# A change to a kernel

A Trainium2 kernel in raw Bass. Each change is traced through the code before it is run; then its result is given, and at the end why.

## The inputs

From the reference program:

~~~python
D_MODEL = 2048
BATCH = 1
SEQ = 256
DEPTH = 1
N_MIXERS = 3
D_FF = 4 * D_MODEL
D_PLE = 256
NORM_EPS = 1e-6
LN_EPS = 1e-5
NEG = -1e30
NSA_HEADS = 16
NSA_KV_HEADS = 4
NSA_HPG = NSA_HEADS // NSA_KV_HEADS
NSA_HEAD_DIM = D_MODEL // NSA_HEADS
NSA_CMP_LEN = 32
NSA_CMP_STRIDE = 16
NSA_CMP_HIDDEN = NSA_HEAD_DIM
NSA_SEL_LEN = 64
NSA_SEL_TOPK = 16
NSA_SEL_LOCAL = 2
NSA_WINDOW = 512
NSA_Q_BLOCK = 32
NSA_FORCE = 1e9
NSA_IN_WIDTH = NSA_HEADS * NSA_HEAD_DIM + 6 * NSA_KV_HEADS * NSA_HEAD_DIM + 3 * NSA_HEADS
CONV_WIDTH = 31
CONV_INNER = D_MODEL
GLA_HEADS = 4
GLA_DK = D_MODEL // 2 // GLA_HEADS
GLA_DV = D_MODEL // GLA_HEADS
GLA_GATE_RANK = 16
GLA_GATE_NORM = 16.0
GLA_CHUNK = 64
GLA_IN_WIDTH = 2 * GLA_HEADS * GLA_DK + 2 * GLA_HEADS * GLA_DV + GLA_GATE_RANK
MIX_WIDTH = D_MODEL
BLOCK = 128
EPS = 1e-6
SWA_HEADS = 16
SWA_KV_HEADS = 2
SWA_HEAD_DIM = 64
SWA_GROUP = SWA_HEADS // SWA_KV_HEADS
WINDOW = 128
REL_BUCKETS = 32
REL_MAX_DIST = 128
MLA_HEADS = 8
def setup_inputs(seed=0):
    out = dict(first_inputs(seed))
    for name, value in second_inputs(seed + 1).items():
        if name != "x":
            out[name + "_2"] = value
    return out
def setup_inputs(seed=0):
    import zlib
    import numpy as np
    out = dict(_drawn_inputs(seed))
    spreads = {}
    factors = {'norm_mix': 8.0,
     'norm_ffn': 3.435,
     'norm_ple': 200.0,
     'norm_final': 2.675,
     'nsa_cmp_pos_k': 8.0,
     'nsa_cmp_pos_v': 8.0,
     'b_mod_2': 3.643,
     'attn_norm_g_2': 8.0,
     'swa_sinks_2': 26.67,
     'rel_bias_2': 3.228,
     'mla_q_norm_g_2': 8.0,
     'mla_kv_norm_g_2': 8.0,
     'mlp_norm_g_2': 6.149,
     'final_norm_g_2': 21.9}
    for name, (base, spread) in spreads.items():
        noise = np.random.default_rng([zlib.crc32(name.encode()), seed]).standard_normal(out[name].shape)
        drawn = base * np.exp(spread * noise) if base else spread * noise
        out[name] = __import__('jax').numpy.asarray(drawn.astype(out[name].dtype))
    for name, factor in factors.items():
        out[name] = (out[name] * factor).astype(out[name].dtype)
    return out
~~~

## The kernel

This version passes the check below. Parts that the changes do not touch are left out, as marked.

~~~python
from contextlib import ExitStack, contextmanager
import concourse.bass as bass
from concourse import mybir
import numpy as np
F32 = mybir.dt.float32
F32R = mybir.dt.float32r
BF16 = mybir.dt.bfloat16
ALU = mybir.AluOpType
ACT = mybir.ActivationFunctionType
AX = mybir.AxisListType
P = 128
S = 256
D = 2048
T = S // P
KC = D // P
BANKS = KC // 2
NW = 512
NG = D // NW
# ... lines 19 to 22 left out
NSA_HEADS, NSA_G, DH = 16, 4, 128
HPG = NSA_HEADS // NSA_G
CMP_LEN, CMP_STRIDE = 32, 16
N_CMP = (S - CMP_LEN) // CMP_STRIDE + 1
CPAD = 32
SWA_HEADS, SWA_KV, SWA_D, WINDOW, BUCKETS = 16, 2, 64, 128, 32
MLA_HEADS, Q_RANK, KV_RANK, NOPE, ROPE, VD = 8, 384, 128, 128, 64, 128
QK = NOPE + ROPE
GT = 3 * P
SLOTS = 4
# ... lines 33 to 35 left out
PARTS = 4
ROWS = P // PARTS
class Counts:
    def __init__(self):
        self.n, self.reg, self.per = {}, None, {}
    def at(self, sem, ahead=0):
        v = self.n.get(sem, 0) + ahead
        return self.reg * self.per[sem] + v if self.reg is not None and self.per.get(sem) else v
    def next(self, sem, k=1):
        self.n[sem] = self.n.get(sem, 0) + k
        return self.at(sem)
@contextmanager
def loop(engine, counts, trips, per):
    before = dict(counts.n)
    with engine.Fori(0, trips) as i:
        counts.reg, counts.per = i, per
        yield i
    counts.reg, counts.per = None, {}
# ... lines 54 to 57 left out
def program(nc, a):
    with ExitStack() as ctx:
        base = (nc.sbuf_base + 63) // 64 * 64
        cursor = [base]
        def place(name, shape, dt=F32, at=None):
            size = int(np.prod(shape[1:])) * (2 if dt == BF16 else 4)
            where = cursor[0] if at is None else at
            if at is None:
                cursor[0] += (size + 31) // 32 * 32
            assert where + size <= nc.sbuf_usable_end, (name, where + size)
            return nc.alloc_sbuf_tensor_at(name, shape, dt, offset=where)
# ... lines 69 to 76 left out
        xs = place("xs", [P, KC, 2, S], F32R)
# ... lines 78 to 80 left out
        summed = place("summed", [P, 4, S], at=work + 4096)
# ... lines 82 to 84 left out
        gsum = place("gsum", [3 * NSA_HEADS, 2, S], at=work + 5120)
        csig = place("csig", [P, NSA_G, N_CMP], at=work + 3584)
        hsum = place("hsum", [P, P], at=work + 7168)
        M = area(24576)
        G = area(16384)
# ... lines 90 to 95 stand in the diff
        vcmp = place("vcmp", [P, NSA_HEADS, DH], at=G)
        cprob = place("cprob", [P, T, NSA_HEADS, CPAD], at=G + 8192)
        cprobT = place("cprobT", [P, NSA_G, S], at=G + 12288)
        crows = place("crows", [P, 2, 2 * S], at=G + 12288)
        pin = place("pin", [P, 2, 2, S], F32R, at=G)
        hidden = place("hidden", [P, KC, 2, S], F32R, at=U)
        heads = place("heads", [P, 32, S], at=U)
        vtok = place("vtok", [P, 2, T, NW], at=U + 32768)
        xn = place("xn", [P, T, D], at=U)
        vrow = place("vrow", [P, 5, P], at=U + 32768)
        gainrow = place("gainrow", [P, D], at=U + 16384)
        embed = place("embed", [P, T, D], at=U + 24576)
# ... lines 108 to 127 left out
        ident = place("ident", [P, P])
# ... lines 129 to 131 left out
        vcol = place("vcol", [P, 2 * P + CMP_LEN + PARTS * KC])
# ... lines 133 to 138 left out
        sumsq = place("sumsq", [P, T, 4])
        norm = place("norm", [P, 3, 4])
# ... lines 141 to 143 left out
        eps = place("eps", [P, 2])
        sumsq2 = place("sumsq2", [P, T, 4])
        COL = dict(mix=0, ffn=16, ple=32, attn=48, mlp=64, q=80, kv=83, b=P, k=P + 96, v=2 * P, c=2 * P + CMP_LEN)
# ... lines 147 to 150 left out
        ps = ctx.enter_context(nc.psum_tensor("ps", [P, 8, 512], F32))
# ... lines 152 to 154 left out
        def sem(name):
            return ctx.enter_context(nc.semaphore(name))
        landed = [sem(f"landed{i}") for i in range(SLOTS)]
        upper_ready, lower_ready, step_used = sem("upper_ready"), sem("lower_ready"), sem("step_used")
        direct_used = sem("direct_used")
        half_copied, evacuated = sem("half_copied"), sem("evacuated")
# ... lines 161 to 174 stand in the diff
        mod_cols = sem("mod_cols")
# ... lines 176 to 181 left out
        gate_half, gate_sum, gate_turned, gate_ready = sem("gate_half"), sem("gate_sum"), sem("gate_turned"), sem("gate_ready")
# ... lines 183 to 193 left out
        act_step, dve_step, pool_step = sem("act_step"), sem("dve_step"), sem("pool_step")
        stored = sem("stored")
        def chunks(w):
            return w.rearrange("(k p) n -> p k n", p=P)
        w_in, w_out = chunks(a["nsa_w_in"][0]), chunks(a["nsa_w_out"][0])
# ... lines 199 to 209 left out
        HALVES = [(0, 2 * NW), (2 * NW, 2 * NW)]
# ... lines 211 to 229 left out
        def _(sp):
# ... lines 231 to 254 left out
            def mods_of(u):
                return (slice(u % KC * P, (u % KC + 1) * P), slice(u // KC * D, (u // KC + 1) * D))
            def group(w, col, row=0, n=NW, mods=None):
                for j in range(4):
                    k = row + 4 * j
                    rows = bass.ds(k, 4) if not isinstance(row, int) else slice(k, k + 4)
                    cols = bass.ds(col, n) if not isinstance(col, int) else slice(col, col + n)
# ... lines 262 to 280 stand in the diff
            group(w_in, KV_COLS["kw"], mods=[mods_of(14), mods_of(15)])
            for name, values in (("k", "vs"), ("v", "vw")):
                group(w_in, KV_COLS[values])
# ... lines 284 to 323 left out
            quarter(ffn1b, ffn2b, 0, None)
# ... lines 325 to 334 stand in the diff
            def link(op):
                op.then_inc(pool_step, 1)
                pool.wait_ge(pool_step, c.next(pool_step))
# ... lines 338 to 354 left out
            nc.gpsimd.tensor_copy(ident_b[:], ident[:]).then_inc(consts, 1)
            pool.dma_start(angle[:, 0], a["cos"].rearrange("(t p) f -> p t f", p=P)).then_inc(aux_landed, 16)
            pool.dma_start(angle[:, 1], a["sin"].rearrange("(t p) f -> p t f", p=P)).then_inc(aux_landed, 16)
            pool.dma_start(sinks[:], a["swa_sinks_2"][0].partition_broadcast(P)).then_inc(aux_landed, 16)
# ... lines 359 to 365 stand in the diff
            pool.dma_start(scratch, table[:]).then_inc(bias_stored, 16)
            pool.wait_ge(bias_stored, 16)
            pool.dma_start(prow[:], a["p"][0, 0].rearrange("(t p) f -> p t f", p=P)).then_inc(p_landed, 16)
            pool.wait_ge(step_used, STEPS_FFN)
# ... lines 370 to 392 left out
        def _(act):
            c = Counts()
            st = dict(unit=0, step=0)
            def link(op):
                op.then_inc(act_step, 1)
                act.wait_ge(act_step, c.next(act_step))
# ... lines 399 to 412 left out
            def split_ahead(steps=SLOTS):
                for s in range(steps):
                    split(4, NW, std_steps(NW)[s % 2], s % 2 == 0)
            def group(before=(), n=NW, start=0):
                for s in range(start, 8):
                    split(4, n, std_steps(n)[s % 2], s % 2 == 0)
                    if 2 <= s < 2 + len(before):
                        before[s - 2](s + 1)
            def group_summed(ahead):
                act.wait_ge(step_used, c.at("steps", -ahead))
# ... lines 423 to 425 left out
                def f(ahead):
                    group_summed(ahead)
                    act.wait_ge(evacuated, c.at("groups"))
                    nc.scalar.activation(half[:], ps[:, 4 * parity:4 * parity + 4, S:2 * S],
                                         ACT.Copy).then_inc(half_copied, 1)
                    c.next("groups")
# ... lines 432 to 437 left out
                def f(ahead):
                    act.wait_ge(squared, c.next(squared))
                    nc.scalar.activation(hidden[:, 4 * g:4 * g + 4, 0, :], summed[:],
                                         ACT.Copy).then_inc(hidden_upper, 1)
# ... lines 442 to 447 left out
            def squares_ahead(load_roots=True):
                if load_roots:
                    link(nc.scalar.activation(norm[:, 1, 2:3], eps[:, 0:1], ACT.Sqrt))
                if st_groups():
                    act.wait_ge(evacuated, c.at("groups"))
                for i, (o, n) in enumerate(PIECES[:-1]):
                    square(0, i, o, n, act_step)
            def root():
# ... lines 456 to 466 stand in the diff
                                     scale=1.0 / D).then_inc(rms_ready, 1)
                c.next(rstd_ready)
            def square_sum(g):
                def f(ahead):
                    act.wait_ge(evacuated, c.at("groups"))
                    square(0, g, g * NW, NW, h_squared)
                return f
            def square_gained(g):
                def f(ahead):
                    act.wait_ge(gained, g + 1)
                    square(0, g, g * NW, NW, squares if g == NG - 1 else act_step, sumsq2)
                return f
            def roots_of_both():
                act.wait_ge(mean_ready, c.next(mean_ready))
                nc.scalar.activation(norm[:, 1, 0:2], norm[:, 0, 0:2], ACT.Sqrt, bias=eps[:, 1:2], scale=1.0 / D)
                nc.scalar.activation(norm[:, 1, 2:4], norm[:, 0, 2:4], ACT.Sqrt, bias=eps[:, 0:1],
                                     scale=1.0 / D).then_inc(rms_ready, 1)
                c.next(rstd_ready)
            def rescale(norms):
                for t in range(T):
                    if t:
# ... lines 488 to 503 stand in the diff
                    act.wait_ge(turned, c.next(turned))
                    for k in (2 * b, 2 * b + 1):
# ... lines 506 to 508 left out
                        else:
                            op = nc.scalar.activation(xs[:, k, 0, :], src, ACT.Identity, scale=gain[:, k:k + 1],
                                                      bias=shift[:, k:k + 1])
# ... lines 512 to 528 stand in the diff
                group([copy_half(1)])
                group([copy_half(0)])
# ... lines 531 to 535 left out
                def f(ahead):
                    act.wait_ge(hidden_folded, i + 1)
                    nc.scalar.activation(csig[:], ps[:, 2, P:P + NSA_G * N_CMP], ACT.Sigmoid).then_inc(cmp_sigmoid, 1)
                return f
            def hidden_copy(i):
                def f(ahead):
                    act.wait_ge(direct_used, 3 * i + 2)
                    nc.scalar.activation(hsum[:], ps[:, 2, 0:P], ACT.Copy).then_inc(hidden_copied, 1)
# ... lines 544 to 655 left out
            for u in range(2):
                for s in range(2):
# ... lines 658 to 666 stand in the diff
                    act.wait_ge(evacuated, c.at("groups"))
                    b = 4 * (c.n["groups"] % 2)
# ... lines 669 to 681 left out
            def last_squares():
# ... lines 683 to 693 left out
                act.wait_ge(evacuated, c.at("groups"))
# ... lines 695 to 697 left out
            link(nc.scalar.activation(norm[:, 1, 2:3], eps[:, 0:1], ACT.Sqrt))
            last_squares()
# ... lines 700 to 706 stand in the diff
                act.wait_ge(lat_squares, 1)
                nc.scalar.activation(norm[:, 1, 0:2], norm[:, 0, 0:2], ACT.Sqrt, bias=eps[:, 0:1], scale=1.0 / Q_RANK)
                nc.scalar.activation(norm[:, 1, 2:4], norm[:, 0, 2:4], ACT.Sqrt, bias=eps[:, 0:1],
                                     scale=1.0 / KV_RANK).then_inc(lat_rms, 1)
            def latent_upper(ahead):
                for k in range(4):
                    act.wait_ge(lat_turned, k // 2 + 1)
                    dst = cqs[:, k, 0, :] if k < 3 else ckvs[:, 0, 0, :]
# ... lines 715 to 765 left out
            act.wait_ge(evacuated, c.at("groups"))
            for i, (o, n) in enumerate(PIECES[:-1]):
                square(0, i, o, n, early_squares)
# ... lines 769 to 780 stand in the diff
            st = dict(unit=0, step=0, mod=0)
            def link(op):
                op.then_inc(dve_step, 1)
                dve.wait_ge(dve_step, c.next(dve_step))
# ... lines 785 to 819 left out
            def split_ahead(first, last):
                for s in range(first, last):
                    split(4, NW, std_steps(NW)[s % 2], s % 2 == 0)
# ... lines 823 to 831 left out
            def group_summed(ahead):
                dve.wait_ge(step_used, c.at("steps", -ahead))
            def done(op):
                op.then_inc(evacuated, 1)
                c.next("groups")
            def own_before():
                if c.n.get("groups", 0):
                    dve.wait_ge(evacuated, c.at("groups"))
            def columns_out(parity, dst):
                def f(ahead):
                    dve.wait_ge(half_copied, c.next(half_copied))
                    done(nc.vector.tensor_tensor(dst, ps[:, 4 * parity:4 * parity + 4, 0:S], half[:], ALU.add))
                return f
            def square(parity):
                def f(ahead):
                    dve.wait_ge(half_copied, c.next(half_copied))
                    done(nc.vector.tensor_tensor(summed[:], ps[:, 4 * parity:4 * parity + 4, 0:S], half[:], ALU.add))
                    own_before()
                    nc.vector.scalar_tensor_tensor(summed[:], summed[:], 0.0, summed[:], ALU.max,
                                                   ALU.mult).then_inc(squared, 1)
                return f
            def lower_hidden(g):
                def f(ahead):
                    dve.wait_ge(hidden_upper, c.next(hidden_upper))
                    nc.vector.tensor_tensor(hidden[:, 4 * g:4 * g + 4, 1, :], summed[:],
                                            hidden[:, 4 * g:4 * g + 4, 0, :], ALU.subtract).then_inc(hidden_ready, 1)
# ... lines 858 to 873 left out
            def copy_rows(parity, dst):
                def f(ahead):
                    group_summed(ahead)
                    done(nc.vector.tensor_copy(dst, rows_of(parity)[:, :, 0:dst.shape[-1]]))
                return f
# ... lines 879 to 885 left out
            def squares_ahead(junk=half_flat):
                own_before()
                for i in range(len(PIECES) - 1):
                    square_piece(i, junk, squares_v)
# ... lines 890 to 895 left out
            def root_mean(first, junk=half_flat):
                first()
                square_piece(len(PIECES) - 1, junk, squares_v)
                mean(len(PIECES))
            def scale_tile(shift=None, gain=None):
                for q in range(4):
                    nc.vector.tensor_scalar(xn[:, 1, q * NW:(q + 1) * NW], h[:, 1, q * NW:(q + 1) * NW],
                                            norm[:, 2, 1:2], None, ALU.mult).then_inc(scaled_v, 1)
# ... lines 904 to 910 stand in the diff
                    for k in (2 * b, 2 * b + 1):
                        src = ps[:, b0 + b % 4, S * (k % 2):S * (k % 2) + S]
# ... lines 913 to 922 left out
                    op.then_inc(x_ready, 1)
                    if shift is not None:
# ... lines 925 to 930 stand in the diff
            def mean_of(t):
                nc.vector.tensor_reduce(norm[:, 0, t:t + 1], sumsq[:, t, 0:len(PIECES)], AX.X, ALU.add).then_inc(mean_ready, 1)
                dve.wait_ge(rms_ready, c.next(rms_ready))
                nc.vector.reciprocal(norm[:, 2, t:t + 1], norm[:, 1, t:t + 1]).then_inc(rstd_ready, 1)
                dve.wait_ge(rstd_ready, c.next(rstd_ready))
            def final_norm(gain, bank):
# ... lines 937 to 942 left out
                for t in range(T):
# ... lines 944 to 949 left out
                    nc.vector.tensor_tensor(hv, sv, hv, ALU.add).then_inc(tile_added, 1)
                    if t == 0:
                        dve.wait_ge(squares, c.next(squares))
                    else:
# ... lines 954 to 974 stand in the diff
            add_mod(1)
            def nothing(ahead):
                pass
            def bias_table_out(ahead):
                dve.wait_ge(bias_sum, 1)
# ... lines 980 to 988 stand in the diff
                group([heads_out(0, i * 2 + 2)], mods=i * 4 + 6)
            def clear(what):
                def f(ahead):
                    own_before()
                    link(nc.vector.memset(what, 0.0))
# ... lines 994 to 1009 left out
            def hidden_silu(i):
                def f(ahead):
                    dve.wait_ge(cmp_sigmoid, i + 1)
                    nc.vector.tensor_tensor(hid[:, :, 3 * CPAD:3 * CPAD + N_CMP],
                                            ps[:, 2, P:P + NSA_G * N_CMP].rearrange("p (g n) -> p g n", n=N_CMP),
                                            csig[:], ALU.mult).then_inc(hid_ready, 1)
# ... lines 1016 to 1019 left out
            group([heads_out(1, 7), clear(hid[:]), clear_both, bias_table_out, blocks(0, 0), blocks(0, 1)],
# ... lines 1021 to 1032 stand in the diff
            flat = cprob[:].rearrange("p t h n -> p (t h) n")[:, :, 0:N_CMP]
            for t in range(T):
                for j in range(HPG):
                    src = ps[:, 6 + t, P * j:P * j + P].rearrange("p (g n) -> p g n", n=CPAD)[:, :, 0:N_CMP]
                    dst = cprob[:, t].rearrange("p (g j) n -> p g j n", g=NSA_G)[:, :, j, 0:N_CMP]
                    op = nc.vector.scalar_tensor_tensor(
                        dst, src, DH ** -0.5, cmask[:, 0, t].unsqueeze(1).to_broadcast([P, NSA_G, N_CMP]), ALU.mult, ALU.add)
            link(op)
            link(nc.vector.tensor_reduce(cstat[:, 0, :], flat, AX.X, ALU.max))
# ... lines 1042 to 1048 stand in the diff
                link(nc.vector.reciprocal(cstat[:, 2, :], cstat[:, 1, :]))
                dve.wait_ge(gate_ready, 1)
# ... lines 1051 to 1061 left out
                def f():
                    b = 6 * i
                    dve.wait_ge(direct_used, 5 + i + 1)
                    nc.vector.tensor_copy(vcmp[:, 8 * i:8 * i + 8, :].rearrange("p h n -> p (h n)"),
                                          ps[:, b:b + 2, :].rearrange("p b n -> p (b n)")).then_inc(cmp_stored, 1)
# ... lines 1067 to 1172 left out
            last(NG - 1)
# ... lines 1174 to 1182 stand in the diff
                    dve.wait_ge(ple_gate, c.next(ple_gate))
                    link(nc.vector.tensor_tensor(sv, sv, embed[:, :, g * NW:(g + 1) * NW], ALU.mult))
                    done(nc.vector.tensor_tensor(hv, sv, hv, ALU.add))
# ... lines 1186 to 1240 left out
                def f(ahead):
                    dve.wait_ge(half_copied, c.next(half_copied))
                    done(nc.vector.tensor_tensor(dst, ps[:, 4 * parity:4 * parity + 4, 0:S], half[:], ALU.add))
                    own_before()
                    link(nc.vector.tensor_scalar(dst, dst, SWA_D ** -0.5, None, ALU.mult))
# ... lines 1246 to 1332 left out
        def _(pe):
# ... lines 1334 to 1338 left out
            def bank_free(p):
                if c.reg is not None or c.n.get("groups", 0) >= 2:
                    pe.wait_ge(evacuated, c.at("groups", -1))
                c.next("groups")
# ... lines 1343 to 1386 left out
            def group_apart(x):
# ... lines 1388 to 1393 left out
                for t in range(T):
                    for s in range(4, 8):
                        if t == 0:
                            held.append(step(2, NW))
                        up, low = held[s - 4]
# ... lines 1399 to 1401 left out
                        if t:
                            op.then_inc(step_used, 1)
# ... lines 1404 to 1419 stand in the diff
                            op = nc.tensor.transpose(ps[:, b0 + b % 4, o:o + P], xn[:, t, k * P:(k + 1) * P], ident[:])
# ... lines 1421 to 1426 stand in the diff
                    form(xs, p, s, up, low).then_inc(step_used, 1)
                    if s + 4 < BANKS:
                        turn(s + 4)
            def sum_mod(wait, before=-1):
                pe.wait_ge(mod_added, wait)
                pe.wait_ge(evacuated, c.at("groups", before))
                for i in range(PARTS):
# ... lines 1434 to 1447 stand in the diff
                group(columns, xs)
            def sums_and_bias():
                sum_mod(PARTS * KC)
                pe.wait_ge(aux_landed, 16 * 5)
                mm(ps[0:SWA_HEADS, 4, 0:P], relb[:], onehot[:], start=True, stop=True).then_inc(bias_sum, 1)
# ... lines 1453 to 1466 left out
                def f():
                    pe.wait_ge(hidden_copied, i + 1)
                    out = ps[:, 2, P:P + NSA_G * N_CMP]
                    mm(out, hsum[:], ident[:, 0:NSA_G * N_CMP], start=True, stop=False)
                    mm(out, hsum[:], ident[:, 64:64 + NSA_G * N_CMP], start=False, stop=True).then_inc(hidden_folded, 1)
# ... lines 1472 to 1665 left out
            def ffn(norms, modulated):
                def between():
# ... lines 1668 to 1671 left out
                quarter(norms, between if modulated else None)
                for q in range(1, QUARTERS):
# ... lines 1674 to 1687 stand in the diff
                pe.wait_ge(mod_stored, 6)
                nc.tensor.transpose(ps[0:6 * KC, 2, 0:P], modcol[:].rearrange("p m k -> p (m k)"),
                                    ident[:]).then_inc(mod_turned, 1)
# ... lines 1691 to 1789 left out
    half_ = ROPE // 2
# ... lines 1791 to 1814 left out
~~~

## The check

Each version is built for the chip and then run in the instruction-level simulator with its race detector on. The run must end, and the outputs must be finite and agree with the reference within bounds. A version can fail by a data race, a semaphore race, a deadlock, NaN or inf, wrong values, a read of memory that it has not written, or a refusal by the build. The simulator fills memory that was never written with NaN and refuses most reads of bytes that still belong to an earlier tile.

## Change 1, to the kernel above

~~~diff
--- before.py
+++ after.py
@@ -90,6 +90,8 @@
         U = area(43008)
         modraw = place("modraw", [P, 2, D], at=M)
         modacc = place("modacc", [P, D // PARTS], at=M + 16384)
+        rstd_wide = place("rstd_wide", [P, T, P], at=M + 18432)
+        rstd_row = place("rstd_row", [P, S], at=M + 19456)
         prob = place("prob", [P, 2, 12 * P], at=M)
         probT = place("probT", [P, 2, 12 * P], at=M + 12288)
         blk = place("blk", [P, CMP_LEN, 64], at=G)
@@ -161,14 +163,16 @@
         squared, hidden_upper, hidden_ready = sem("squared"), sem("hidden_upper"), sem("hidden_ready")
         mod_landed = [sem(f"mod_landed{i}") for i in range(2)]
         mod_added, mod_summed, mod_stored = sem("mod_added"), sem("mod_summed"), sem("mod_stored")
-        x_landed = [sem(f"x_landed{i}") for i in range(T)]
+        x_landed = [sem(f"x_landed{i}") for i in range(NG)]
+        c_landed, mix_landed, mix_turned, mix_col = sem("c_landed"), sem("mix_landed"), sem("mix_turned"), sem("mix_col")
+        in_squares, wide_ready, wide_turned, row_ready = sem("in_squares"), sem("wide_ready"), sem("wide_turned"), sem("row_ready")
         c_spread, rows_landed, aux_landed, consts = sem("c_spread"), sem("rows_landed"), sem("aux_landed"), sem("consts")
         rows_turned, cols_ready, c_sigmoid, c_ready = sem("rows_turned"), sem("cols_ready"), sem("c_sigmoid"), sem("c_ready")
         bias_placed, bias_sum, bias_table, bias_stored = sem("bias_placed"), sem("bias_sum"), sem("bias_table"), sem("bias_stored")
         h_ready, squares, squares_v, mean_ready = sem("h_ready"), sem("squares"), sem("squares_v"), sem("mean_ready")
         rms_ready, rstd_ready = sem("rms_ready"), sem("rstd_ready")
         h_squared, gained, h_rescaled = sem("h_squared"), sem("gained"), sem("h_rescaled")
-        tile_summed = sem("tile_summed")
+        tile_summed, embed_out = sem("tile_summed"), sem("embed_out")
         tile_done, tile_added, early_squares, pregained = sem("tile_done"), sem("tile_added"), sem("early_squares"), sem("pregained")
         out_a, out_v = sem("out_a"), sem("out_v")
         scaled_a, scaled_v, turned, x_upper, x_ready = sem("scaled_a"), sem("scaled_v"), sem("turned"), sem("x_upper"), sem("x_ready")
@@ -262,19 +266,21 @@
                     unit(w[:, rows, cols], 4, n)
                     if mods and j >= 2:
                         mod_unit(*mods[j - 2])
-            for t in range(T):
-                sp.dma_start(h[:, t, :], a["x"][0, t * P:(t + 1) * P, :]).then_inc(x_landed[t], 16)
-            vecs = [(a["norm_mix"][0], 0, 0), (a["norm_ffn"][0], 16, 0), (a["norm_ple"][0], 32, 0),
-                    (a["attn_norm_g_2"][0], 48, 0), (a["mlp_norm_g_2"][0], 64, 0),
-                    (a["mla_q_norm_g_2"][0], 80, 0), (a["mla_kv_norm_g_2"][0], 83, 0),
-                    (a["b_mod_2"][0], 0, 1)]
-            for v, r, j in vecs:
-                n = v.shape[0] // P
-                sp.dma_start(vrow[r:r + n, j, :], v.rearrange("(r c) -> r c", c=P)).then_inc(rows_landed, 16)
-            sp.dma_start(vrow[96:128, 1, :], a["nsa_cmp_pos_k"][0]).then_inc(rows_landed, 16)
-            sp.dma_start(vrow[0:32, 2, :], a["nsa_cmp_pos_v"][0]).then_inc(rows_landed, 16)
-            sp.dma_start(vrow[0:PARTS * KC, 3, 0:ROWS], a["c_2"][0].rearrange("(m b) -> m b", b=ROWS)).then_inc(rows_landed, 16)
-            group(w_in, 0, mods=[mods_of(0), mods_of(1)])
+            x_tiles = a["x"][0].rearrange("(t p) n -> p t n", p=P)
+            def x_quarter(i):
+                cols = slice(i * NW, (i + 1) * NW)
+                sp.dma_start(h[:, :, cols], x_tiles[:, :, cols]).then_inc(x_landed[i], 16)
+            def first_unit(j):
+                unit(w_in[:, 4 * j:4 * j + 4, 0:NW], 4, NW)
+            x_quarter(0)
+            first_unit(0)
+            x_quarter(1)
+            first_unit(1)
+            x_quarter(2)
+            x_quarter(3)
+            for j in (2, 3):
+                first_unit(j)
+                mod_unit(*mods_of(j - 2))
             group(w_in, NW, mods=section_rows(2, 0))
             with loop(sp, c, 5, {lower_ready: 8, mod_added: 2 * PARTS}) as i:
                 group(w_in, i * NW + 2 * NW, mods=section_rows(i * 2 + 4, 0))
@@ -325,10 +331,11 @@
             with loop(sp, c, QUARTERS - 1, {lower_ready: 64}) as i:
                 quarter(ffn1b, ffn2b, i + 1, None)
             for t in range(T):
-                for (o, n), (ready, count) in zip(HALVES, ((out_a, t + 1), (out_v, 2 * t + 2))):
-                    sp.wait_ge(ready, count)
-                    sp.dma_start(a["out"][0, t * P:(t + 1) * P, o:o + n], h[:, t, o:o + n]).then_inc(stored, 16)
-            sp.wait_ge(stored, 16 * 2 * T)
+                for i, ready, count in ((2, out_v, 1), (0, out_a, 1), (1, out_a, 2), (3, out_v, 2)):
+                    sp.wait_ge(ready, 2 * t + count)
+                    cols = slice(i * NW, (i + 1) * NW)
+                    sp.dma_start(a["out"][0, t * P:(t + 1) * P, cols], h[:, t, cols]).then_inc(stored, 16)
+            sp.wait_ge(stored, 16 * NG * T)
         @block.gpsimd
         def _(pool):
             c = Counts()
@@ -359,7 +366,7 @@
             pool.dma_start(onehot[:], a["bucket_onehot"]).then_inc(aux_landed, 16)
             pool.dma_start(relb[:], a["rel_bias_2"]).then_inc(aux_landed, 16)
             nc.gpsimd.memset(table[:], NEG).then_inc(bias_placed, 1)
-            pool.wait_ge(rows_landed, 16 * 11)
+            pool.wait_ge(c_landed, 16)
             nc.gpsimd.tensor_copy(vrow[0:PARTS * KC, 4, :].rearrange("m (b q) -> m b q", q=PARTS),
                                   vrow[0:PARTS * KC, 3, 0:ROWS].unsqueeze(2).to_broadcast([PARTS * KC, ROWS, PARTS])).then_inc(c_spread, 1)
             pool.wait_ge(bias_table, 1)
@@ -456,11 +463,11 @@
                 act.wait_ge(mean_ready, c.next(mean_ready))
                 nc.scalar.activation(norm[:, 1, 0:2], norm[:, 0, 0:2], ACT.Sqrt, bias=eps[:, 0:1],
                                      scale=1.0 / D).then_inc(rms_ready, 1)
-                c.next(rstd_ready)
             def root_mean(first):
                 first()
                 square(0, len(PIECES) - 1, *PIECES[-1], squares)
                 root()
+                c.next(rstd_ready)
             def root_of(t):
                 act.wait_ge(mean_ready, c.next(mean_ready))
                 nc.scalar.activation(norm[:, 1, t:t + 1], norm[:, 0, t:t + 1], ACT.Sqrt, bias=eps[:, 0:1],
@@ -488,16 +495,20 @@
                         act.wait_ge(scaled_v, 4 * norms)
                     nc.scalar.activation(h[:, t, :], h[:, t, :], ACT.Copy,
                                          scale=norm[:, 2, 2 + t:3 + t]).then_inc(h_rescaled, 1)
-            def to_features(gain, shift=None, ahead=SLOTS):
-                act.wait_ge(rstd_ready, c.at(rstd_ready))
+            def to_features(gain, shift=None, ahead=SLOTS, behind_scales=None, behind=None):
+                if not behind:
+                    act.wait_ge(rstd_ready, c.at(rstd_ready))
                 b0 = 4 * ((st_groups() + 1) % 2)
                 def scale(q):
                     nc.scalar.activation(xn[:, 0, q * NW:(q + 1) * NW], h[:, 0, q * NW:(q + 1) * NW], ACT.Copy,
                                          scale=norm[:, 2, 0:1]).then_inc(scaled_a, 1)
-                scale(0)
-                scale(1)
+                if not behind:
+                    scale(0)
+                    scale(1)
+                if behind_scales:
+                    behind_scales()
                 for b in range(BANKS):
-                    if b in (1, 3):
+                    if b in (1, 3) and not behind:
                         scale((b + 3) // 2)
                     if b == 0 and shift is not None:
                         act.wait_ge(mod_cols, c.next(mod_cols))
@@ -512,17 +523,41 @@
                     op.then_inc(x_upper, 1)
                     if b >= ahead:
                         split(4, NW, std_steps(NW)[b % 2], b % 2 == 0)
+                    if behind and b in behind:
+                        behind[b]()
             def st_groups():
                 return c.n.get("groups", 0)
             def all_evacuated():
                 act.wait_ge(evacuated, c.at("groups"))
-            act.wait_ge(consts, 1)
-            act.wait_ge(x_landed[0], 16)
-            squares_ahead()
-            root_mean(lambda: None)
-            split_ahead(2)
+            vecs = [(a["norm_ffn"][0], 16, 0), (a["norm_ple"][0], 32, 0),
+                    (a["attn_norm_g_2"][0], 48, 0), (a["mlp_norm_g_2"][0], 64, 0),
+                    (a["mla_q_norm_g_2"][0], 80, 0), (a["mla_kv_norm_g_2"][0], 83, 0),
+                    (a["b_mod_2"][0], 0, 1)]
+            act.dma_start(vrow[0:KC, 0, :], a["norm_mix"][0].rearrange("(r c) -> r c", c=P)).then_inc(mix_landed, 16)
+            act.dma_start(vrow[0:PARTS * KC, 3, 0:ROWS], a["c_2"][0].rearrange("(m b) -> m b", b=ROWS)).then_inc(c_landed, 16)
+            for v, r, j in vecs:
+                n = v.shape[0] // P
+                act.dma_start(vrow[r:r + n, j, :], v.rearrange("(r c) -> r c", c=P)).then_inc(rows_landed, 16)
+            act.dma_start(vrow[96:128, 1, :], a["nsa_cmp_pos_k"][0]).then_inc(rows_landed, 16)
+            act.dma_start(vrow[0:32, 2, :], a["nsa_cmp_pos_v"][0]).then_inc(rows_landed, 16)
+            def tile_squares(t, half_):
+                def f():
+                    if t == 0:
+                        for i in range(2):
+                            act.wait_ge(x_landed[2 * half_ + i], 16)
+                    o = half_ * 2 * NW
+                    nc.scalar.activation(summed[:].rearrange("p a s -> p (a s)"), h[:, t, o:o + 2 * NW], ACT.Square,
+                                         accum_out=sumsq[:, t, half_:half_ + 1]).then_inc(in_squares, 1)
+                    act.wait_ge(in_squares, c.next(in_squares))
+                return f
+            def last_squares_in():
+                tile_squares(1, 1)()
+                act.wait_ge(consts, 1)
+                link(nc.scalar.activation(norm[:, 1, 2:3], eps[:, 0:1], ACT.Sqrt))
+            act.wait_ge(mix_col, 1)
+            to_features(vcol[:, COL["mix"]:COL["mix"] + KC], ahead=0,
+                        behind={3: tile_squares(0, 0), 4: tile_squares(1, 0), 5: tile_squares(0, 1), 6: last_squares_in, 7: root})
             act.wait_ge(cols_ready, 1)
-            to_features(vcol[:, COL["mix"]:COL["mix"] + KC], ahead=2)
             nc.scalar.activation(silu_c[:], vcol[:, COL["c"]:COL["c"] + PARTS * KC], ACT.Sigmoid).then_inc(c_sigmoid, 1)
             group([first_half])
             with loop(act, c, 3, {"steps": 16, "groups": 2, **{l: 32 for l in landed}}):
@@ -658,9 +693,14 @@
                     split(2, 1024, (0, 2, 512 * s, 512), s == 0)
             none(0)
             root_mean(all_evacuated)
+            def first_embed():
+                group_summed(NG - 1)
+                nc.scalar.activation(embed[:, :, 0:NW], ps[:, e0:e0 + 2, :], ACT.Copy).then_inc(embed_out, 1)
+                split_ahead(2)
             for g in range(NG):
                 none(0)
-            to_features(vcol[:, COL["ple"]:COL["ple"] + KC], ahead=0)
+            e0 = 4 * ((st_groups() + 1) % 2) + 2
+            to_features(vcol[:, COL["ple"]:COL["ple"] + KC], ahead=2, behind_scales=first_embed)
             def gate_of(g):
                 def f(ahead):
                     group_summed(ahead)
@@ -700,7 +740,7 @@
             roots_of_both()
             p0 = st_groups() % 2
             to_features(affine[:], modcol[:, 0, :], ahead=SLOTS - 1)
-            rescale(4)
+            rescale(3)
             def nothing(ahead):
                 pass
             def latent_roots(ahead):
@@ -769,12 +809,13 @@
             none(0)
             act.wait_ge(tile_added, 1)
             square(0, len(PIECES) - 1, *PIECES[-1], squares)
-            o, n = HALVES[0]
             for t in range(T):
                 root_of(t)
                 act.wait_ge(rstd_ready, c.at(rstd_ready))
                 act.wait_ge(pregained, t + 1)
-                nc.scalar.activation(h[:, t, o:o + n], h[:, t, o:o + n], ACT.Copy, scale=norm[:, 2, t:t + 1]).then_inc(out_a, 1)
+                for i in range(2):
+                    v = h[:, t, i * NW:(i + 1) * NW]
+                    nc.scalar.activation(v, v, ACT.Copy, scale=norm[:, 2, t:t + 1]).then_inc(out_a, 1)
         @block.vector
         def _(dve):
             c = Counts()
@@ -904,7 +945,7 @@
                 if shift is not None:
                     nc.vector.scalar_tensor_tensor(affine[:], shift[1], 1.0, gain, ALU.add, ALU.mult).then_inc(mod_cols, 1)
                     dve.wait_ge(mod_cols, c.next(mod_cols))
-            def to_features(gain, shift=None, ahead=SLOTS - 1, mods=None):
+            def to_features(gain, shift=None, ahead=SLOTS - 1, mods=None, behind=None):
                 b0 = 4 * ((c.n.get("groups", 0) + 1) % 2)
                 for b in range(BANKS):
                     dve.wait_ge(x_upper, c.next(x_upper))
@@ -925,6 +966,8 @@
                         dve.wait_ge(x_ready, c.at(x_ready, b + 1))
                     if b >= ahead:
                         split(4, NW, std_steps(NW)[b % 2], b % 2 == 0)
+                    if behind and b == 2:
+                        behind()
                     if mods is not None and b in (5, 7):
                         add_mod(mods + (b == 7))
                 c.next(x_ready, BANKS)
@@ -954,21 +997,29 @@
                         dve.wait_ge(tile_added, 2)
                         square_piece(len(PIECES) - 1, half_flat, squares_v)
                     mean_of(t)
+                    o1 = HALVES[0][1]
+                    nc.vector.tensor_scalar(h[:, t, o1:o], h[:, t, o1:o], norm[:, 2, t:t + 1], None, ALU.mult).then_inc(out_v, 1)
                     nc.vector.scalar_tensor_tensor(hv, hv, norm[:, 2, t:t + 1], gainlast[:, o:o + n],
                                                    ALU.mult, ALU.mult).then_inc(out_v, 1)
-                    o1 = HALVES[0][1]
-                    nc.vector.tensor_scalar(h[:, t, o1:o], h[:, t, o1:o], norm[:, 2, t:t + 1], None, ALU.mult).then_inc(out_v, 1)
                 dve.wait_ge(out_v, 2 * T)
-            dve.wait_ge(x_landed[1], 16)
-            squares_ahead()
-            root_mean(lambda: None)
-            scale_tile()
+            dve.wait_ge(mix_turned, 1)
+            nc.vector.tensor_copy(vcol[:, 0:KC], ps[:, 1, 0:KC]).then_inc(mix_col, 1)
             dve.wait_ge(rows_turned, 1)
-            nc.vector.tensor_copy(vcol[:, 0:84], ps[:, 0, 0:84])
+            nc.vector.tensor_copy(vcol[:, KC:84], ps[:, 0, KC:84])
             nc.vector.tensor_copy(vcol[:, P:], ps[:, 0, P:2 * P + CMP_LEN + PARTS * KC]).then_inc(cols_ready, 1)
             dve.wait_ge(cols_ready, 1)
-            split_ahead(0, 2)
-            to_features(vcol[:, COL["mix"]:COL["mix"] + KC], ahead=2)
+            to_features(vcol[:, COL["mix"]:COL["mix"] + KC], ahead=0)
+            dve.wait_ge(in_squares, 2 * T)
+            nc.vector.tensor_reduce(norm[:, 0, 0:2], sumsq[:, :, 0:2], AX.X, ALU.add).then_inc(mean_ready, 1)
+            dve.wait_ge(rms_ready, c.next(rms_ready))
+            link(nc.vector.reciprocal(norm[:, 2, 0:2], norm[:, 1, 0:2]))
+            dve.wait_ge(consts, 1)
+            for t in range(T):
+                op = nc.vector.tensor_scalar(rstd_wide[:, t, :], ident[:], 0.0, norm[:, 2, t:t + 1], ALU.mult, ALU.add)
+            op.then_inc(wide_ready, 1)
+            dve.wait_ge(wide_turned, 1)
+            nc.vector.tensor_copy(rstd_row[:], ps[:, 4, 0:S]).then_inc(row_ready, 1)
+            dve.wait_ge(row_ready, 1)
             dve.wait_ge(c_sigmoid, 1)
             link(nc.vector.tensor_tensor(silu_c[:], silu_c[:], vcol[:, COL["c"]:COL["c"] + PARTS * KC], ALU.mult))
             add_mod(0)
@@ -980,9 +1031,21 @@
                 dve.wait_ge(bias_placed, 1)
                 nc.vector.tensor_copy(table[:, P - 1:2 * P - 1], ps[0:SWA_HEADS, 4, 0:P]).then_inc(bias_table, 1)
             def heads_out(parity, i):
-                return columns_out(parity, heads[:, bass.ds(i * 4, 4), :])
+                def f(ahead):
+                    dst = heads[:, bass.ds(i * 4, 4), :]
+                    columns_out(parity, dst)(ahead)
+                    own_before()
+                    link(nc.vector.tensor_tensor(dst, dst, rstd_row[:].unsqueeze(1).to_broadcast([P, 4, S]), ALU.mult))
+                return f
+            def values_out(dst):
+                def f(ahead):
+                    group_summed(ahead)
+                    for t in range(T):
+                        op = nc.vector.tensor_scalar(dst[:, t], ps[:, t, :], norm[:, 2, t:t + 1], None, ALU.mult)
+                    done(op)
+                return f
             group([heads_out(0, 0)], mods=2)
-            per = {"steps": 16, "groups": 2, upper_ready: 16, half_copied: 2, mod_added: 4 * PARTS,
+            per = {"steps": 16, "groups": 2, upper_ready: 16, half_copied: 2, dve_step: 2, mod_added: 4 * PARTS,
                    mod_landed[0]: 32 * PARTS, mod_landed[1]: 32 * PARTS}
             with loop(dve, c, 3, per) as i:
                 group([heads_out(1, i * 2 + 1)], mods=i * 4 + 4)
@@ -1021,12 +1084,12 @@
                   store=0)
             split(KC, 48, (0, KC, 0, 48), True)
             st["unit"] += 3
-            copy_rows(0, vtok[:, 0])(1)
+            values_out(vtok[:, 0])(1)
             def gates_sum(ahead):
                 dve.wait_ge(gate_half, 1)
                 done(nc.vector.tensor_tensor(gsum[:, 1, :], ps[0:48, 4, 0:S], gsum[:, 0, :], ALU.add))
                 own_before()
-                nc.vector.tensor_copy(gsum[:, 0, :], gsum[:, 1, :]).then_inc(gate_sum, 1)
+                nc.vector.tensor_tensor(gsum[:, 0, :], gsum[:, 1, :], rstd_row[0:48, :], ALU.mult).then_inc(gate_sum, 1)
             group([gates_sum, hidden_silu(0), keys_out, blocks(1, 0), blocks(1, 1)])
             st["unit"] += 3
             dve.wait_ge(c_scores, 1)
@@ -1042,7 +1105,7 @@
             nc.vector.tensor_tensor(flat, flat, cstat[:, 0, :].unsqueeze(2).to_broadcast([P, T * NSA_HEADS, N_CMP]),
                                     ALU.subtract).then_inc(c_shifted, 1)
             hidden_silu(1)(0)
-            copy_rows(0, vtok[:, 1])(0)
+            values_out(vtok[:, 1])(0)
             def compressed_probs():
                 dve.wait_ge(c_exp, 1)
                 link(nc.vector.tensor_reduce(cstat[:, 1, :], flat, AX.X, ALU.add))
@@ -1174,9 +1237,18 @@
             split(2, 1024, (0, 2, 512, 512), False)
             root_mean(own_before)
             scale_tile()
-            for g in range(NG):
-                copy_rows(st_par(), embed[:, :, g * NW:(g + 1) * NW])(NG - 1 - g)
-            to_features(vcol[:, COL["ple"]:COL["ple"] + KC], ahead=0, mods=8)
+            q0 = 4 * st_par()
+            def embed_copy(g, bank, behind, tiles=slice(0, T)):
+                group_summed(behind)
+                done(nc.vector.tensor_copy(embed[:, tiles, g * NW:(g + 1) * NW], ps[:, bank:bank + T, :][:, tiles]))
+            embed_copy(1, q0, NG - 2)
+            split_ahead(0, 1)
+            embed_copy(2, q0 + 2, NG - 2)
+            def last_embed():
+                dve.wait_ge(embed_out, 1)
+                for t in range(T):
+                    embed_copy(3, q0 + 2, 3, slice(t, t + 1))
+            to_features(vcol[:, COL["ple"]:COL["ple"] + KC], ahead=1, mods=8, behind=last_embed)
             def gated(g):
                 def f(ahead):
                     sv, hv = half[:].rearrange("p (t a) s -> p t (a s)", t=T), h[:, :, g * NW:(g + 1) * NW]
@@ -1404,16 +1476,39 @@
                     if t == 0:
                         op.then_inc(tile_done, 1)
             st["par"] = 1
-            def group_turned(form, norms):
+            def group_raw(form, x, between):
                 p = st["par"] = (st["par"] + 1) % 2
                 b0 = 4 * (1 - p)
-                if c.n.get("groups", 0):
-                    pe.wait_ge(evacuated, c.at("groups"))
                 c.next("groups")
                 def turn(b):
+                    pe.wait_ge(x_landed[b // 2], 16)
+                    for k in (2 * b, 2 * b + 1):
+                        for t in range(T):
+                            o = S * (k % 2) + t * P
+                            op = nc.tensor.transpose(ps[:, b0 + b % 4, o:o + P], h[:, t, k * P:(k + 1) * P], ident[:])
+                    op.then_inc(turned, 1)
+                turn(0)
+                turn(1)
+                turn_vectors()
+                for s in range(8):
+                    pe.wait_ge(x_ready, s + 1)
+                    up, low = step(2, NW)
+                    form(x, p, s, up, low).then_inc(step_used, 1)
+                    for b in (2, 3) if s == 0 else (s + 3,) if s < 5 else ():
+                        turn(b)
+                    if s in between:
+                        between[s]()
+            def group_turned(form, norms, filler=None):
+                p = st["par"] = (st["par"] + 1) % 2
+                b0 = 4 * (1 - p)
+                if filler is None:
+                    if c.n.get("groups", 0):
+                        pe.wait_ge(evacuated, c.at("groups"))
+                    c.next("groups")
+                def turn(b):
                     if b % 2 == 0:
-                        pe.wait_ge(scaled_a, 4 * norms + b // 2 + 1)
-                        pe.wait_ge(scaled_v, 4 * norms + b // 2 + 1)
+                        pe.wait_ge(scaled_a, 4 * (norms - 1) + b // 2 + 1)
+                        pe.wait_ge(scaled_v, 4 * (norms - 1) + b // 2 + 1)
                     for k in (2 * b, 2 * b + 1):
                         for t in range(T):
                             o = S * (k % 2) + t * P
@@ -1421,6 +1516,9 @@
                     op.then_inc(turned, 1)
                 for b in range(4):
                     turn(b)
+                if filler:
+                    filler()
+                    c.next("groups")
                 for s in range(8):
                     pe.wait_ge(x_ready, BANKS * norms + s + 1)
                     up, low = step(2, NW)
@@ -1434,14 +1532,24 @@
                     op = nc.tensor.transpose(ps[:, 2, i * P:(i + 1) * P], modacc[:, i * P:(i + 1) * P], ident[:])
                 op.then_inc(mod_summed, 1)
             pe.wait_ge(consts, 1)
-            pe.wait_ge(rows_landed, 16 * 11)
-            for j, n in ((0, 84), (1, P), (2, CMP_LEN)):
-                nc.tensor.transpose(ps[:, 0, j * P:j * P + n], vrow[0:n, j, :], ident[0:n, 0:n])
-            n, o = PARTS * KC, 2 * P + CMP_LEN
-            pe.wait_ge(c_spread, 1)
-            op = nc.tensor.transpose(ps[:, 0, o:o + n], vrow[0:n, 4, :], ident[0:n, 0:n])
-            op.then_inc(rows_turned, 1)
-            group_turned(columns, 0)
+            pe.wait_ge(mix_landed, 16)
+            nc.tensor.transpose(ps[:, 1, 0:KC], vrow[0:KC, 0, :], ident[0:KC, 0:KC]).then_inc(mix_turned, 1)
+            def turn_vectors():
+                pe.wait_ge(rows_landed, 16 * 9)
+                for j, n in ((0, 84), (1, P), (2, CMP_LEN)):
+                    nc.tensor.transpose(ps[:, 0, j * P:j * P + n], vrow[0:n, j, :], ident[0:n, 0:n])
+                n, o = PARTS * KC, 2 * P + CMP_LEN
+                pe.wait_ge(c_spread, 1)
+                op = nc.tensor.transpose(ps[:, 0, o:o + n], vrow[0:n, 4, :], ident[0:n, 0:n])
+                op.then_inc(rows_turned, 1)
+                pe.wait_ge(cols_ready, 1)
+            def turn_wide():
+                pe.wait_ge(wide_ready, 1)
+                for t in range(T):
+                    op = nc.tensor.transpose(ps[:, 4, t * P:(t + 1) * P], rstd_wide[:, t, :], ident[:])
+                op.then_inc(wide_turned, 1)
+            group_raw(columns, xs, {6: turn_wide})
+            pe.wait_ge(row_ready, 1)
             group(columns, xs)
             with loop(pe, c, 3, {lower_ready: 16, "groups": 2}):
                 group(columns, xs)
@@ -1674,14 +1782,29 @@
                     quarter(None, between if modulated else None, apart=not modulated and q == QUARTERS - 1)
             ffn(1, True)
             pe.wait_ge(p_ready, 1)
-            for g in range(NG):
-                st["par"] = (st["par"] + 1) % 2
-                bank_free(st["par"])
+            q0 = 4 * ((st["par"] + 1) % 2)
+            ffn_groups = c.n["groups"]
+            def embed_group(bank):
                 up, low = step(2, NW)
                 for k in range(2):
-                    op = rows(pin, st["par"], k, k, up, low, k == 0, k == 1)
+                    for t in range(T):
+                        xu, xl = (pin[:, k, j, t * P:(t + 1) * P] for j in range(2))
+                        out = ps[:, bank + t, :]
+                        mm(out, xu, up[:, k, :], start=(k == 0), stop=False)
+                        mm(out, xu, low[:, k, :], start=False, stop=False)
+                        op = mm(out, xl, up[:, k, :], start=False, stop=(k == 1))
                 op.then_inc(step_used, 1)
-            group_turned(tokens, 2)
+            def last_embed():
+                pe.wait_ge(evacuated, ffn_groups + 2)
+                embed_group(q0 + 2)
+            pe.wait_ge(evacuated, ffn_groups - 1)
+            embed_group(6 - q0)
+            embed_group(q0)
+            embed_group(q0 + 2)
+            c.next("groups", NG)
+            pe.wait_ge(evacuated, ffn_groups)
+            pe.wait_ge(embed_out, 1)
+            group_turned(tokens, 2, last_embed)
             for g in range(1, NG):
                 group(tokens, xs)
             def turn_modulation():
~~~

### Trace

1. The hunks in order.
- Buffers: `rstd_wide` and `rstd_row` sit at M+18432 and M+19456.
- Semaphores: `x_landed` grows to four, and ten others are new.
- SP: x is loaded by column quarters, interleaved with the first four weight units. The output leaves in quarters.
- Pool: it waits for `c_landed`.
- ACT: `c.next(rstd_ready)` moves to `root_mean`; `to_features` gains hooks; the vector DMAs move here; `first_embed` is new; `rescale(3)`; `out_a` rises twice per tile.
- DVE: a raw first norm, rstd applied in `heads_out`, `values_out` and the gates, and embed copies at chosen banks.
- PE: `group_raw`, `turn_vectors`, `turn_wide`, `embed_group`, and a filler in `group_turned`.

2. Space. `modraw` takes 2·2048·4 = 16384 bytes and `modacc` 2048, ending at M+18432. The two new tensors take 1024 each and end at M+20480, inside the 24576 of M. `probT` (from M+12288) overlaps them, as its attention phase comes after the gates; its writers are in left-out lines.

3. Vector loads. `rows_landed` gets 7 + 2 = 9 DMAs, matching `16 * 9`. Norm_mix and c_2 have their own semaphores. The transpose of `vrow[0:84, 0]` reads rows 0–15 too, and PE has already passed `mix_landed`. The `vrow[..., 4]` read is behind `c_spread`, which Pool raises after `c_landed`.

4. Is PSUM safe at the start? `mix_turned` uses bank 1, `turn_vectors` bank 0, and group 0 accumulates in parity 0. `turn_vectors` ends with `pe.wait_ge(cols_ready, 1)`, raised by the DVE copy that follows both other copies, so banks 0 and 1 are read before the first matmul. ACT reads the gain only after `mix_col`.

5. `group_raw` by hand: `b0 = 4`. Turns 0 and 1 use banks 4 and 5. At s=0, after `x_ready` ≥ 1, turns 2 and 3 fill banks 6 and 7. At s=1, `x_ready` ≥ 2 precedes turn 4 into bank 4 (needs 1). At s=4, `x_ready` ≥ 5 precedes turn 7 into bank 7 (needs 4). Block b reads columns 256b to 256b+255, so `x_landed[b // 2]` is the right quarter. Each of the eight blocks splits one step on both engines, and four units of two steps give eight.

6. Can PE stall at s=6 in `turn_wide`? It needs `wide_ready`. DVE needs `x_upper` 8, `in_squares` 4 and `rms_ready`. Turn 7 was issued at s=4. ACT squares after blocks 3, 4, 5 and 6, and calls `root` only after block 7 and its split. DVE's reduction needs only those earlier squares, so `mean_ready` then arrives. No cycle forms.

7. `turn_wide` writes bank 4 with `x_ready` ≥ 7, so block 4 has been consumed. DVE copies it to `rstd_row`, and PE waits `row_ready` before the next group takes banks 4–7. `ident * 0.0 + rstd` is finite once `consts` is passed; its transpose puts the token scale along the row, as `heads_out` needs.

8. Squares: `summed` has 4·256 = 1024 elements, matching half a row. `in_squares` is raised four times, only by ACT, which waits after each. DVE reduces `sumsq[:, :, 0:2]`, both columns written. Work-area neighbours in left-out lines cannot be checked.

9. Is every projection scaled? Heads groups 0 to 7 cover 32 heads, that is 16 queries and four KV sets; the two value sets pass through `values_out`; the gates multiply by `rstd_row[0:48, :]`. `columns_out` raises `evacuated` before the in-place scaling, so could a reader start early? `blocks` are on DVE, after `link`. Any later `evacuated` rise follows that link too. In the three-trip loop each trip links twice, and `dve_step: 2` was added to `per`.

10. Norm counts. The first norm no longer raises `scaled_a` or `scaled_v`, so norm 1 needs 0+1 and norm 2 needs 4+1: `4 * (norms - 1)`. Rescale after three scaled norms is 12. `x_ready` still rises eight times in the first norm, so `BANKS * norms` stays. In the first norm neither engine counts `rstd_ready`, and `root_mean` counts it later. Any further callers are left out.

11. PLE banks. Let N be the groups before it; q0 = 4·(N mod 2). PE puts embed 0 in 6−q0, embed 1 in q0, embed 2 and 3 in q0+2. ACT's e0 is 4·((N+5) mod 2)+2 = 6−q0, the same. The last FFN group has the other parity; its two token tiles fill 4−q0 and 5−q0, the single-copy row layout, so waiting for N−1 suffices for embed 0. Before the transposes PE waits for N and `embed_out`, which frees all four transpose banks.

12. Step offsets. Let E be the step total after the embed splits. ACT waits E−3: embed 0. DVE waits E−2: embed 1. After one extra split, E+1−2 = E−1: embed 2. At b=2 it has split three, so E+3−3 = E: embed 3. ACT splits 2+6, DVE 1+7: eight each.

13. Does the filler deadlock? PE issues turns 0–3, needing only scales 0 and 1, then waits for N+2, which DVE's copies of embeds 1 and 2 give before its `to_features`. DVE's split of E+2 reuses, in a four-deep ring, the step of embed 2, already used. ACT's split of E+3 needs embed 3, which the filler runs without needing block 3. The ring depth is in left-out lines, though `split_ahead(steps=SLOTS)` implies four.

14. Evacuation. Embeds 1 and 2 add two and the halved copy of embed 3 adds two, giving N+4. PE's next `bank_free` asks for N+4. DVE computes `b0` with N+2, the same parity as N+4. Token matmuls in q0 and q0+1 run beside DVE reads of q0+2 and q0+3; the Trainium skill's PSUM page makes collisions a matter of same bank and quadrant, so these are clear.

15. Embed bytes overlap `hidden` at U+24576, but each copy waits for an embed step that PE runs after the last FFN matmul. The `gated` read of column block 0 follows DVE's `embed_out` wait.

16. Output: DVE raises `out_v` for quarter 2, then quarter 3; ACT raises `out_a` for 0, then 1. SP waits `2 * t + count` in that pairing, and eight stores make 16·4·2.

17. No fault was found. The riskiest access is embed 0 in 6−q0 beside an unevacuated group, closed by the two-bank token layout and `pe.wait_ge(embed_out, 1)`. Residual doubt lies in left-out lines: M and work-area users and `root` callers. A pass is forecast.

Verdict before the run: it passes the check (chance of passing: 74 in 100).

### Result

The version passed the check. It also gave the right result on a Trainium2 chip.

## Why change 1 passed

A near version failed with a semaphore race:

~~~text
SemaphoreRace: Pool (I-1803) waits for semaphore $130 rows_landed >= 16, which can be met by Activation (I-1835) (incremented it to 16) and also by Activation (I-1842) (incremented it to 128): on hardware the wait may pass after either.
~~~

From that version to this one:

~~~diff
--- before.py
+++ after.py
@@ -165,5 +165,5 @@
         mod_added, mod_summed, mod_stored = sem("mod_added"), sem("mod_summed"), sem("mod_stored")
         x_landed = [sem(f"x_landed{i}") for i in range(NG)]
-        mix_landed, mix_turned, mix_col = sem("mix_landed"), sem("mix_turned"), sem("mix_col")
+        c_landed, mix_landed, mix_turned, mix_col = sem("c_landed"), sem("mix_landed"), sem("mix_turned"), sem("mix_col")
         in_squares, wide_ready, wide_turned, row_ready = sem("in_squares"), sem("wide_ready"), sem("wide_turned"), sem("row_ready")
         c_spread, rows_landed, aux_landed, consts = sem("c_spread"), sem("rows_landed"), sem("aux_landed"), sem("consts")
@@ -367,5 +367,5 @@
             pool.dma_start(relb[:], a["rel_bias_2"]).then_inc(aux_landed, 16)
             nc.gpsimd.memset(table[:], NEG).then_inc(bias_placed, 1)
-            pool.wait_ge(rows_landed, 16)
+            pool.wait_ge(c_landed, 16)
             nc.gpsimd.tensor_copy(vrow[0:PARTS * KC, 4, :].rearrange("m (b q) -> m b q", q=PARTS),
                                   vrow[0:PARTS * KC, 3, 0:ROWS].unsqueeze(2).to_broadcast([PARTS * KC, ROWS, PARTS])).then_inc(c_spread, 1)
@@ -535,5 +535,5 @@
                     (a["b_mod_2"][0], 0, 1)]
             act.dma_start(vrow[0:KC, 0, :], a["norm_mix"][0].rearrange("(r c) -> r c", c=P)).then_inc(mix_landed, 16)
-            act.dma_start(vrow[0:PARTS * KC, 3, 0:ROWS], a["c_2"][0].rearrange("(m b) -> m b", b=ROWS)).then_inc(rows_landed, 16)
+            act.dma_start(vrow[0:PARTS * KC, 3, 0:ROWS], a["c_2"][0].rearrange("(m b) -> m b", b=ROWS)).then_inc(c_landed, 16)
             for v, r, j in vecs:
                 n = v.shape[0] // P
@@ -1536,5 +1536,5 @@
             nc.tensor.transpose(ps[:, 1, 0:KC], vrow[0:KC, 0, :], ident[0:KC, 0:KC]).then_inc(mix_turned, 1)
             def turn_vectors():
-                pe.wait_ge(rows_landed, 16 * 10)
+                pe.wait_ge(rows_landed, 16 * 9)
                 for j, n in ((0, 84), (1, P), (2, CMP_LEN)):
                     nc.tensor.transpose(ps[:, 0, j * P:j * P + n], vrow[0:n, j, :], ident[0:n, 0:n])
~~~

The easiest place to break was Pool's spread of c_2. It reads `vrow[0:PARTS * KC, 3, 0:ROWS]`, so it must follow that one load, while ACT has other row loads in flight.

In the near version the c_2 load and nine others (seven in `vecs`, two position tables) all raised `rows_landed`, and Pool waited `rows_landed >= 16`. The message says I-1835 can meet that wait by bringing the semaphore to 16, and so can I-1842, which brought it to 128. These are likely the c_2 load and the eighth of the ten, `b_mod_2`. The count 16 does not identify whose data arrived, so `vrow` could be read stale.

The rule is in the message. The Trainium skill's DMA page agrees: with two DMAs in flight on one semaphore, increments of a later one can fill the count before the earlier has landed, so it advises one semaphore per in-flight slot.

Here c_2 alone raises `c_landed`, and `pool.wait_ge(c_landed, 16)` asks for everything that semaphore receives in the printed lines. The nine remaining loads raise `rows_landed`, and PE waits `16 * 9`, the full sum, which only all of them can reach. PE's `16 * 10` before was also a full sum, and the message does not name it. The near version on a chip: not run.

The trace in hindsight. Step 3 decided the part that the near run tests: it gave c_2 its own semaphore, counted 7 + 2 = 9 row loads and tied the spread to `c_landed`. It did not state why a partial count on a semaphore shared with unordered loads would be unsafe, and step 17 placed the greatest risk elsewhere, in embed 0.

Step 1 is false in "ten others are new": nine are (`c_landed`, `mix_landed`, `mix_turned`, `mix_col`, `in_squares`, `wide_ready`, `wide_turned`, `row_ready`, `embed_out`).

Step 2 (the phase of `probT`), step 8 (work area), step 9 (`blocks`), step 10 (other callers) and step 13 (ring depth) rested on left-out lines. The simulator pass shows no race or deadlock from them under this check; the correct chip result is a separate run.

To carry over. When DMA loads are regrouped over semaphores, check that every increment that a wait does not count is ordered after that wait or after the increments that it counts; a load that must be awaited alone, beside loads ordered in neither way, needs a semaphore of its own.
